# A change to a kernel

A Trainium2 kernel in Tile. Each change is traced through the code before it is run; then its result is given, and at the end why.

## The inputs

From the reference program:

~~~python
D_MODEL = 1024
BATCH = 1
SEQ = 1024
DEPTH = 1
N_META = 16
GRID_W = 64
EPS = 1e-6
MLA_HEADS = 8
MLA_NOPE = 128
MLA_ROPE = 64
MLA_V = 128
MLA_Q_RANK = 256
MLA_KV_RANK = 256
MLA_WIDTH = MLA_HEADS * MLA_V
ROPE_BASE = 10000.0
Q_BLOCK = 128
NA_HEADS = 16
NA_HEAD_DIM = 64
NA_WIDTH = NA_HEADS * NA_HEAD_DIM
NA_WIN_R = 8
NA_WIN_C = 16
D_INNER = MLA_WIDTH + NA_WIDTH
IN_SIZES = (MLA_Q_RANK, MLA_KV_RANK, MLA_ROPE, MLA_WIDTH, NA_WIDTH, NA_WIDTH, NA_WIDTH, NA_WIDTH)
D_IN_PROJ = sum(IN_SIZES)
kernel_name = "hybrid_mla_neighbourhood_attention_encoder_layer"
_drawn_inputs = setup_inputs
def setup_inputs(seed: int = 0) -> dict:
    key = jax.random.key(seed)
    ks = jax.random.split(key, 20)
    f32 = jnp.float32
    def nrm(k, shape, scale):
        return jax.random.normal(k, shape, f32) * scale
    def gain(k, shape):
        return 1.0 + 0.05 * jax.random.normal(k, shape, f32)
    return {
        "x": jax.random.normal(ks[0], (BATCH, SEQ, D_MODEL), f32),
        "meta_tokens": nrm(ks[1], (N_META, D_MODEL), 1.0),
        "norm_w": gain(ks[2], (DEPTH, D_MODEL)),
        "w_in": nrm(ks[3], (DEPTH, D_MODEL, D_IN_PROJ), D_MODEL ** -0.5),
        "q_lat_norm_w": gain(ks[4], (DEPTH, MLA_Q_RANK)),
        "kv_lat_norm_w": gain(ks[5], (DEPTH, MLA_KV_RANK)),
        "w_uq": nrm(ks[6], (DEPTH, MLA_Q_RANK, MLA_HEADS * (MLA_NOPE + MLA_ROPE)), MLA_Q_RANK ** -0.5),
        "w_ukv": nrm(ks[7], (DEPTH, MLA_KV_RANK, MLA_HEADS * (MLA_NOPE + MLA_V)), MLA_KV_RANK ** -0.5),
        "mla_qn_w": gain(ks[8], (DEPTH, MLA_NOPE)),
        "mla_qpe_w": gain(ks[9], (DEPTH, MLA_ROPE)),
        "mla_kn_w": gain(ks[10], (DEPTH, MLA_NOPE)),
        "mla_kpe_w": gain(ks[11], (DEPTH, MLA_ROPE)),
        "na_q_norm_w": gain(ks[12], (DEPTH, NA_HEAD_DIM)),
        "na_k_norm_w": gain(ks[13], (DEPTH, NA_HEAD_DIM)),
        "na_rel_bias": nrm(ks[14], (DEPTH, NA_HEADS, 2 * NA_WIN_R - 1, 2 * NA_WIN_C - 1), 0.5),
        "na_meta_bias": nrm(ks[15], (DEPTH, NA_HEADS, N_META), 0.5),
        "w_out": nrm(ks[16], (DEPTH, D_INNER, D_MODEL), D_INNER ** -0.5),
    }
def setup_inputs(seed=0):
    import zlib
    import numpy as np
    out = dict(_drawn_inputs(seed))
    spreads = {}
    factors = {'norm_w': 7.907,
     'q_lat_norm_w': 8.0,
     'kv_lat_norm_w': 8.0,
     'mla_qn_w': 8.0,
     'mla_qpe_w': 8.0,
     'mla_kn_w': 8.0,
     'mla_kpe_w': 8.0,
     'na_q_norm_w': 8.0,
     'na_k_norm_w': 8.0,
     'na_meta_bias': 5.907}
    for name, (base, spread) in spreads.items():
        noise = np.random.default_rng([zlib.crc32(name.encode()), seed]).standard_normal(out[name].shape)
        drawn = base * np.exp(spread * noise) if base else spread * noise
        out[name] = jnp.asarray(drawn.astype(out[name].dtype))
    for name, factor in factors.items():
        out[name] = (out[name] * factor).astype(out[name].dtype)
    return out
~~~

## The kernel

This version passes the check below. Parts that the changes do not touch are left out, as marked.

~~~python
from contextlib import ExitStack
import numpy as np
import concourse.bass as bass
import concourse.tile as tile
from concourse import mybir
from concourse._compat import with_exitstack
from concourse.masks import make_identity
F32 = mybir.dt.float32
F32R = mybir.dt.float32r
AF = mybir.ActivationFunctionType
ALU = mybir.AluOpType
AX = mybir.AxisListType
PSUM = bass.MemoryType.PSUM
DRAM = bass.MemoryType.DRAM
P = 128
D = 1024
NC = D // P
NT = 8
NM = 16
H = 8
NPAIR = 8
ROWS, COLS = 16, 64
# ... lines 23 to 28 left out
WI = 400
WE = 272
KS = 144
L = 1040
# ... lines 33 to 38 left out
def hybrid_layer(ctx, tc, x, meta, norm_w, w_na, w_g, w_lat, lat_w, w_uq, w_ukv, vec128, qpe_w, kpe_w,
                 na_w, rel_bias, meta_bias, w_out, c_rope, c_ropem, c_sel, c_rowmask, c_imask, out):
    nc = tc.nc
    ctx.enter_context(tc.manual_schedule(engines={mybir.EngineType.PE}))
    V, S, G, T = nc.vector, nc.scalar, nc.gpsimd, nc.tensor
    const = ctx.enter_context(tc.tile_pool(name="const", bufs=1))
    dram = ctx.enter_context(tc.tile_pool(name="dram", bufs=1, space=DRAM))
# ... lines 46 to 53 left out
    def load_bc(ap, n, name, pool=const):
        t = pool.tile([P, n], F32, name=name)
        nc.sync.dma_start(t, bass.AP(tensor=ap.tensor, offset=ap.offset, ap=[[0, P], [1, n]]))
        return t
    base_d = dram.tile([16, P, NB * ROWS], F32, name="base_d")
    g_d = dram.tile([16, P, D], F32, name="g_d")
    y_d = dram.tile([16, P, D], F32, name="y_d")
    small = ctx.enter_context(tc.tile_pool(name="small", bufs=6))
    def rstd(ss, n, cnt, np_=P):
        v = small.tile([P, n], F32, name="rs_v", tag=f"rs_v{n}")[:np_]
        y = small.tile([P, n], F32, name="rs_y", tag=f"rs_y{n}")[:np_]
        t = small.tile([P, n], F32, name="rs_t", tag=f"rs_t{n}")[:np_]
        if isinstance(cnt, float):
            G.tensor_scalar(v, ss, cnt, EPS, op0=ALU.mult, op1=ALU.add)
        else:
            G.tensor_tensor(v, ss, cnt[:np_], op=ALU.mult)
            G.tensor_scalar(v, v, EPS, None, op0=ALU.add)
        G.tensor_tensor(y, v, mhalf[:np_, :n], op=ALU.pow)
        G.tensor_tensor(t, y, y, op=ALU.mult)
        G.tensor_tensor(t, t, v, op=ALU.mult)
        G.tensor_scalar(t, t, -0.5, 1.5, op0=ALU.mult, op1=ALU.add)
        G.tensor_tensor(y, y, t, op=ALU.mult)
        return y
    def lo_of(dst, src, hi, eng=V):
        eng.tensor_tensor(dst, src, f(hi), op=ALU.subtract)
    def mm(o, l, r, start, stop):
# ... lines 80 to 88 stand in the diff
    hTl = hp.tile([P, NC, D], F32R, name="hTl")
    hM = hp.tile([P, NC, NM], F32R, name="hM")
    hMl = hp.tile([P, NC, NM], F32R, name="hMl")
    def bank(tag):
        return psA.tile([P, 512], F32, name=f"ps_{tag}", tag=tag)
    def h_of(t, lo):
# ... lines 95 to 110 stand in the diff
    def proj(acc, t, w, s0, s1, c0=0, c1=NC):
        for c in range(c0, c1):
            for a, b in ((0, 0), (0, 1), (1, 0)):
                mm(acc, h_of(t, a)[:, c, :], w[b](c)[:, s0:s1],
                   c == 0 and a == 0 and b == 0, c == NC - 1 and a == 1)
    gctx = ExitStack()
    gp = gctx.enter_context(tc.tile_pool(name="gp", bufs=2))
# ... lines 118 to 129 stand in the diff
        r = rstd(ss, 1, 1.0 / D, n)
        h = sp.tile([P, D], F32, name="h", bufs=3)[:n]
        V.scalar_tensor_tensor(h, xt, r[:, 0:1], nwb[:n], op0=ALU.mult, op1=ALU.mult)
        hn[t] = h
    def h_tr(t):
        n = P if t < NT else NM
        h = hn.pop(t)
        for hf in range(2):
            ps = bank("tr" if hf else "o").rearrange("p (c q) -> p c q", c=4)[:, :, :n]
            for c in range(4):
                tr(ps[:, c, :], h[:, (hf * 4 + c) * P:(hf * 4 + c + 1) * P])
            cs = slice(hf * 4, hf * 4 + 4)
            dh = hT[:, cs, t * P:(t + 1) * P] if t < NT else hM[:, cs, :]
            dl = hTl[:, cs, t * P:(t + 1) * P] if t < NT else hMl[:, cs, :]
            S.copy(dh, ps)
            lo_of(dl, ps, dh)
    def gate(blk, w, s0, hf):
        acc = bank("acc" if hf else "s")
        ts_ = slice(hf * 512, hf * 512 + 512)
        for c in range(NC):
            mm(acc, w[0](c)[:, s0:s0 + P], hT[:, c, ts_], c == 0, False)
            mm(acc, w[0](c)[:, s0:s0 + P], hTl[:, c, ts_], False, False)
            mm(acc, w[1](c)[:, s0:s0 + P], hT[:, c, ts_], False, c == NC - 1)
        th = gp.tile([P, 512], F32, name="th")
        S.activation(th, acc, AF.Tanh, scale=0.5)
# ... lines 155 to 170 stand in the diff
    gate(1, gw, P, 0)
    h_tr(6)
    h_tr(7)
    gate(2, gw, 2 * P, 0)
    h_tr(NT)
    for b in range(3):
        gate(b, gw, b * P, 1)
    sel = load(c_sel, [120, ROWS, P], "sel", sp1)
    selr = sp1.tile([120, ROWS, P], F32R, name="selr")
    S.copy(selr, sel)
    rmask = load(c_rowmask, [P, ROWS], "rmask", sp1)
    rb = sp1.tile([120, 16, NB], F32, name="rb")
# ... lines 183 to 185 left out
    rbh = sp1.tile([120, 16, NB], F32R, name="rbh")
    rbl = sp1.tile([120, 16, NB], F32R, name="rbl")
    S.copy(rbh, rb)
    lo_of(rbl, rb, rbh)
    base = sp1.tile([P, 16, NB, ROWS], F32, name="base")
    def bias_rows(rk):
        ps = bank("tr" if rk % 2 else "o")[:, :384].rearrange("p (h b) -> p h b", h=16)
# ... lines 193 to 195 left out
    for gr in range(1, 6):
        gw = g_load(gr)
# ... lines 198 to 210 left out
    np1 = nx.enter_context(tc.tile_pool(name="na1", bufs=1, reuse_waits="tile"))
    np2 = nx.enter_context(tc.tile_pool(name="na2", bufs=2, reuse_waits="tile"))
# ... lines 213 to 217 left out
    PT = {}
    for j in range(2):
        for k in ("hi", "lo"):
            PT[j, k] = np1.tile([P, 4 * 384], F32R, name=f"PT{j}{k}")
    st = {}
    def na_load(p):
        d = st[p] = {}
        d["w"] = w_load(lambda k: w_na[p, :, 2 * k:2 * k + 2, :], 384)
    def na_bias(p):
# ... lines 227 to 231 left out
        b7 = np2.tile([P, 2, WE], F32, name="b7", bufs=1)
        mb = metab[:, 2 * p:2 * p + 2, :]
        im = imask[:, None, :].to_broadcast([P, 2, WI])
        G.tensor_copy(b0[:, :, 0:128], bs[:, :, 128:256])
        G.tensor_copy(b0[:, :, 128:144], mb)
        G.tensor_copy(b0[:, :, 144:272], bs[:, :, 256:384])
        for o, bb, w in ((0, 0, 128), (144, 8, 128), (288, 16, 112)):
            G.tensor_tensor(bi[:, :, o:o + w], bs[:, :, bb * 16:bb * 16 + w], im[:, :, o:o + w], op=ALU.add)
        G.memset(bi[:, :, 128:144], NEG)
        G.tensor_copy(bi[:, :, 272:288], mb)
        G.tensor_copy(b7[:, :, 0:128], bs[:, :, 0:128])
        G.tensor_copy(b7[:, :, 128:144], mb)
        G.tensor_copy(b7[:, :, 144:272], bs[:, :, 128:256])
        d["bi"], d["b0"], d["b7"] = bi, b0, b7
    def v_split(dst, src, n):
        s2 = src.rearrange("p (j d) -> p j d", j=2)
        S.copy(dst[:n, 0:4:3, :], s2)
        lo_of(dst[:n, 1:3, :], s2, dst[:n, 0:4:3, :])
    def na_nat(src, n, width):
# ... lines 251 to 257 stand in the diff
        r = rstd(ss, g, 1.0 / 64, n)
        r3 = raw.rearrange("p (g d) -> p g d", g=g)
        V.tensor_tensor(r3, r3, r[:, :, None].to_broadcast([n, g, 64]), op=ALU.mult)
        return raw
    def kslot(d, k, t0, t1, meta_):
        a = d[k].rearrange("p (t k) -> p t k", k=KS)[:, t0:t1]
        return a[:, :, :NM] if meta_ else a[:, :, NM:]
    def na_meta(p):
        d = st[p]
        d["kT"] = np2.tile([P, NT * KS], F32R, name="kT")
        d["kTl"] = np2.tile([P, NT * KS], F32R, name="kTl")
        d["V"], d["q"], d["ql"], d["nat"] = {}, {}, {}, {}
        acc = bank("acc")
        proj(acc[:NM, :256], NT, d["w"], 128, 384)
        Vm = np2.tile([NM, 4, 64], F32R, name="Vm")
        v_split(Vm, acc[:NM, 128:256], NM)
        d["Vm"] = Vm
        d["natm"] = na_nat(acc[:NM, :128], NM, 128)
    def na_meta_tr(p):
        d = st[p]
        ps = bank("tr")
        tr(ps[:, :NM], d["natm"])
        pb = ps[:, None, :NM].to_broadcast([P, NT, NM])
        S.copy(kslot(d, "kT", 0, NT, True), pb)
        lo_of(kslot(d, "kTl", 0, NT, True), pb, kslot(d, "kT", 0, NT, True))
# ... lines 283 to 289 stand in the diff
        d = st[p]
        nat = d["nat"].pop(t)
        ps = bank("tr")
        tr(ps[:, :P], nat[:, :P])
        tr(ps[:, P:2 * P], nat[:, P:])
        qh = np2.tile([P, P], F32R, name="qh", bufs=4)
        ql = np2.tile([P, P], F32R, name="ql", bufs=4)
        kh, kl = kslot(d, "kT", t, t + 1, False)[:, 0], kslot(d, "kTl", t, t + 1, False)[:, 0]
        S.copy(kh, ps[:, P:2 * P])
        lo_of(kl, ps[:, P:2 * P], kh)
        S.activation(qh, ps[:, :P], AF.Copy, scale=qkwn)
        V.scalar_tensor_tensor(ql, ps[:, :P], qkwn, f(qh), op0=ALU.mult, op1=ALU.subtract)
        d["q"][t], d["ql"][t] = qh, ql
    def na_vp(p, t):
        d = st[p]
        vp = np2.tile([P, 4, 64], F32R, name="Vp", bufs=3)
        nc.sync.dma_start(f(vp[:NM]), f(d["Vm"]))
        nc.sync.dma_start(f(vp[NM:]), f(d["V"][t + 1][:112]))
# ... lines 308 to 310 left out
    def na_qk(p, t):
# ... lines 312 to 317 left out
        for j in range(2):
# ... lines 319 to 323 left out
            sb = np2.tile([P, WI], F32, name="s_sb", bufs=3)[:, :w]
# ... lines 325 to 331 left out
    def na_ptr(p, t, j):
        d = st[p]
        base_c = (t % 4) * 384
        sb = d["p", j]
        ps = bank("tr")
# ... lines 337 to 351 left out
    def na_pv(p, t):
# ... lines 353 to 378 left out
        if i == 3:
            y = np2.tile([P, 512], F32, name="y_na")
            for j in range(2):
                a, b = slice(64 * j, 64 * j + 64), slice(64 - 64 * j, 128 - 64 * j)
                S.copy(y[a], d["o"][j][b])
                V.tensor_tensor(y[a], y[a], d["o"][j][a], op=ALU.add)
            d["y"] = y
            gt = np2.tile([P, 512], F32, name="gt")
            nc.sync.dma_start(gt, g_d[8 + p, :, hf * 512:hf * 512 + 512])
            d["gt"] = gt
            r = small.tile([P, 4, 2], F32, name="nr", bufs=2)
            V.reciprocal(r, d["sum", hf])
            rw = np2.tile([P, 4, 2, 64], F32, name="nrw", bufs=1)
            V.tensor_copy(rw, r[:, :, :, None].to_broadcast([P, 4, 2, 64]))
            d["rw"] = rw
    def na_fin(p, hf):
        d = st[p]
        rp = bank("tr")
        for n in range(4):
            tr(rp[:, n * P:(n + 1) * P], d["rw"][:, n].rearrange("p a b -> p (a b)"))
        gt, y = d["gt"], d["y"]
# ... lines 400 to 418 stand in the diff
        if on(pr):
            proj(acc[:, :384], t, st[p]["w"], 0, 384, 0, 4)
        if on(b):
            na_pv(*divmod(b, NT))
        if on(a):
            na_ptr(*divmod(a, NT), 0)
        if on(pr):
            proj(acc[:, :384], t, st[p]["w"], 0, 384, 4, 6)
        if on(a):
# ... lines 428 to 443 stand in the diff
    lctx = ctx.enter_context(ExitStack())
    latp = lctx.enter_context(tc.tile_pool(name="latp", bufs=1, side="right", reuse_waits="tile"))
    mk = lctx.enter_context(tc.tile_pool(name="mk", bufs=2, side="right", reuse_waits="tile"))
    qlT = [latp.tile([P, 2, D], F32R, name=f"qlT{i}") for i in range(2)]
    klT = [latp.tile([P, 2, L], F32R, name=f"klT{i}") for i in range(2)]
    KH = latp.tile([P, L], F32R, name="KH")
    KL = latp.tile([P, L], F32R, name="KL")
    v128 = load(vec128, [P, 2], "v128", latp)
    qkw = latp.tile([P, 1], F32, name="qkw")
    V.tensor_tensor(qkw, v128[:, 0:1], v128[:, 1:2], op=ALU.mult)
    def rope_tab(dst, wb, cs, n, nt):
        for k in range(4):
            wi = (0, 1, 1, 0)[k]
            G.tensor_tensor(dst[:n, :nt, k, :], cs[:n, :nt, (0, 0, 2, 1)[k], :],
                            wb[:n, None, wi * 32:wi * 32 + 32].to_broadcast([n, nt, 32]), op=ALU.mult)
    def rope(dst, src, tab, n, nh):
        tmp = small.tile([P, nh, 64], F32, name="rope_t", tag=f"rope_t{nh}", bufs=2)[:n]
        tb = lambda k0, k1: tab[:, None, k0:k1, :].to_broadcast([n, nh, k1 - k0, 32])
        v4 = lambda a: a.rearrange("p h (k d) -> p h k d", d=32)
        G.tensor_tensor(v4(tmp)[:, :, 0:1, :], v4(src)[:, :, 1:2, :], tb(2, 3), op=ALU.mult)
        G.tensor_tensor(v4(tmp)[:, :, 1:2, :], v4(src)[:, :, 0:1, :], tb(3, 4), op=ALU.mult)
        G.tensor_tensor(v4(src), v4(src), tb(0, 2), op=ALU.mult)
        two = lambda a: a[:, :, None, :].to_broadcast([n, nh, 2, 64])
        G.tensor_tensor(dst, two(src), two(tmp), op=ALU.add)
    tabq = latp.tile([P, NT, 4, 32], F32, name="tabq")
    cnt = latp.tile([P, 2], F32, name="cnt")
    G.memset(cnt[:, 0:1], 1.0 / 256)
    G.memset(cnt[:, 1:2], 1.0 / 64)
    cq = latp.tile([P, 2, 2], F32, name="cq")
    G.memset(cq[:, :, 0:1], 1.0 / 128)
# ... lines 474 to 489 stand in the diff
        ts_ = slice(t * P, t * P + n)
        for c in range(2):
            mm(acc, lT[0][:, c, ts_], w[0][:, c, :], c == 0, False)
            mm(acc, lT[0][:, c, ts_], w[1][:, c, :], False, False)
            mm(acc, lT[1][:, c, ts_], w[0][:, c, :], False, c == 1)
    def kv_tile(h, t, bank):
        n = P if t < NT else NM
# ... lines 497 to 510 stand in the diff
        ps = bank("tr")[:, :n]
        tr(ps, st.pop(("kn", h, t)))
        kc = slice(t * P, t * P + n)
        kT = st["kT", h]
        S.copy(kT[0][:, kc], ps)
        lo_of(kT[1][:, kc], ps, kT[0][:, kc])
# ... lines 517 to 523 stand in the diff
        kpw = load_bc(kpe_w, 64, "kpw", l1)
        tabk = l1.tile([P, NT + 1, 4, 32], F32, name="tabk")
        rope_tab(tabk[:, NT:], kpw, csm, NM, 1)
        rope_tab(tabk, kpw, cs, P, NT)
        rope_tab(tabq, qpw, cs, P, NT)
        nats = {}
        def lat_nat(t, acc, q):
            n = P if t < NT else NM
            k = 1 if q else 2
            ss = small.tile([P, 2], F32, name="ssl")[:n, :k]
            sq = l2.tile([P, 320], F32, name="sql")[:n]
            S.activation(sq[:, :256], acc[:, :256], AF.Square, accum_out=ss[:, 0:1])
            if not q:
                S.activation(sq[:, 256:], acc[:, 256:], AF.Square, accum_out=ss[:, 1:2])
            r = rstd(ss, k, cnt[:, :k], n)
            nat = l2.tile([P, 320], F32, name="natl", bufs=3)[:n]
            V.tensor_scalar(nat[:, :256], acc[:, :256], r[:, 0:1], None, op0=ALU.mult)
            if not q:
                V.tensor_scalar(nat[:, 256:], acc[:, 256:], r[:, 1:2], None, op0=ALU.mult)
                kr = l2.tile([P, 1, 2, 64], F32, name="kr")[:n]
                rope(kr, nat[:, 256:].rearrange("p (h d) -> p h d", h=1), tabk[:n, t], n, 1)
                nats["r", t] = kr
            nats[q, t] = nat
        def lat_tr(t, q):
            n = P if t < NT else NM
            kc = slice(t * P, t * P + n)
            ps = bank("tr").rearrange("p (k n) -> p k n", k=4)[:, :, :n]
            nat = nats.pop((q, t))
            for k in range(2):
                tr(ps[:, k, :], nat[:, k * P:(k + 1) * P])
            if not q:
                tr(ps[:, 2, :], nats.pop(("r", t)).rearrange("p h k d -> p (h k d)"))
            dst = qlT if q else klT
            for k in range(2):
                w = lw[:, k + (0 if q else 2):][:, :1]
                S.activation(dst[0][:, k, kc], ps[:, k, :], AF.Copy, scale=w)
                V.scalar_tensor_tensor(dst[1][:, k, kc], ps[:, k, :], w, f(dst[0][:, k, kc]),
                                       op0=ALU.mult, op1=ALU.subtract)
            if not q:
# ... lines 563 to 603 stand in the diff
            s2 = sq.rearrange("p (h d) -> p h d", h=2)
            ss = small.tile([P, 2, 2], F32, name="mqss")
            V.tensor_reduce(ss[:, :, 0:1], s2[:, :, :P], axis=AX.X, op=ALU.add)
            V.tensor_reduce(ss[:, :, 1:2], s2[:, :, P:], axis=AX.X, op=ALU.add)
            r = rstd(ss.rearrange("p a b -> p (a b)"), 4, cq.rearrange("p a b -> p (a b)"))
# ... lines 609 to 615 stand in the diff
            raw, qr = st.pop(("qn", hp_, t))
            ps = mbank("tr").rearrange("p (k n) -> p k n", k=4)
# ... lines 618 to 624 stand in the diff
            lo_of(qs[64:, 2], ps[64:, 2:4, :], qs[64:, 2])
            st["q", hp_, t] = qs
        def m_qk(h, t, b):
            j = h % 2
            kT = st["kT", h]
            if b == 0:
                st["sb", h, t] = m2.tile([P, L], F32, name="m_sb", bufs=3)
                st["mx", h, t] = small.tile([P, 3], F32, name="mmx")
            qs = st["q", h // 2, t]
            c0, w = SB[b]
            s_ps = mbank("s")[:, :w]
            ks = slice(c0, c0 + w)
            mm(s_ps, qs[:, 0, j, :], kT[0][:, ks], True, False)
            mm(s_ps, qs[:, 0, j, :], kT[1][:, ks], False, False)
            mm(s_ps, qs[:, 1, j, :], kT[0][:, ks], False, False)
            mm(s_ps, qs[:, 2, j, :], KH[:, ks], False, False)
            mm(s_ps, qs[:, 2, j, :], KL[:, ks], False, True)
            V.tensor_scalar(st["sb", h, t][:, ks], s_ps, 1.0, LOW, op0=ALU.mult, op1=ALU.max,
                            accum_out=st["mx", h, t][:, b:b + 1])
        def m_exp(h, t):
            sb, mx = st["sb", h, t], st.pop(("mx", h, t))
            if t % 2 == 0:
                st["ms", h, t // 2] = small.tile([P, 2], F32, name="msum", bufs=3)
            nm = small.tile([P, 1], F32, name="mnm")
            nm2 = small.tile([P, 1], F32, name="mnm2")
            V.tensor_reduce(nm, mx, axis=AX.X, op=ALU.max)
            V.tensor_scalar(nm2, nm, -SCALE, None, op0=ALU.mult)
            S.activation(sb, sb, AF.Exp, scale=SCALE, bias=nm2, accum_out=st["ms", h, t // 2][:, t % 2:t % 2 + 1])
        def m_ptr(h, t, g):
            sb = st["sb", h, t]
            i = t % 2
            if i == 0 and g == 0:
# ... lines 657 to 674 stand in the diff
                st["o"] = mbank("o")[:, :256]
            o = st["o"]
            for k in range(k0, k1):
                n = P if k < NT else NM
                for a, b in ((0, 0), (0, 1), (1, 0)):
                    mm(o, Vt[:n, k, a, :], PTt[b][:n, k, :], k == 0 and a == 0 and b == 0, k == NT and a == 1)
            if k1 > NT:
                r = small.tile([P, 2], F32, name="mr", bufs=2)
                V.reciprocal(r, st.pop(("ms", h, blk)))
                rp = mbank("tr")[:, :256]
                for n in range(2):
                    tr(rp[:, n * P:(n + 1) * P], r[:, n:n + 1].to_broadcast([P, P]))
                qc = slice(blk * 256, blk * 256 + 256)
                gt = m2.tile([P, 256], F32, name="mgt")
                nc.sync.dma_start(gt, g_d[h, :, qc])
                V.tensor_tensor(gt, gt, rp, op=ALU.mult)
# ... lines 691 to 779 stand in the diff
    ang = np.arange(L, dtype=f32)[:, None] * inv[None, :].astype(f32)
    cos = np.cos(ang.astype(np.float64)).astype(f32)
    sin = np.sin(ang.astype(np.float64)).astype(f32)
    tab = np.stack([cos, sin, -sin], axis=1)
    real = tab[NM:].reshape(ROWS, COLS, 3, 32).transpose(1, 0, 2, 3).reshape(NT, P, 3, 32)
    c_rope = np.ascontiguousarray(real.transpose(1, 0, 2, 3))
    c_ropem = np.ascontiguousarray(tab[:NM].reshape(NM, 1, 3, 32))
    rq = np.arange(ROWS)
    r0 = np.clip(rq - WR // 2, 0, ROWS - WR)
# ... lines 789 to 809 left out
def _layout(a):
# ... lines 811 to 814 left out
    xs = a["x"][0].reshape(ROWS, COLS, D).transpose(1, 0, 2).reshape(ROWS * COLS, D)
    r = dict(
# ... lines 817 to 819 left out
        w_uq=a["w_uq"][0], w_ukv=a["w_ukv"][0],
# ... lines 821 to 830 left out
def kernel(**inputs):
# ... lines 832 to 836 left out
    for name in _ORDER:
        a = host[name]
        arrays[f"in_{name}_dram"] = a
        args.append(nc.dram_tensor(f"in_{name}_dram", a.shape, mybir.dt.from_np(a.dtype), kind="ExternalInput").ap())
    args.append(nc.dram_tensor("out_0_dram", (ROWS * COLS, D), F32, kind="ExternalOutput").ap())
# ... lines 842 to 846 left out
~~~

## The check

Each version is built for the chip and then run in the instruction-level simulator with its race detector on. The run must end, and the outputs must be finite and agree with the reference within bounds. A version can fail by a data race, a semaphore race, a deadlock, NaN or inf, wrong values, a read of memory that it has not written, or a refusal by the build. The simulator fills memory that was never written with NaN and refuses most reads of bytes that still belong to an earlier tile. Tile gives a tile its slot at its first write; tiles of one tag take their slots in the order in which the code first writes them, while other ready work may be reordered; a deadlock over slots is found when the kernel is built.

## Change 1, to the kernel above

~~~diff
--- before.py
+++ after.py
@@ -80,9 +80,9 @@
         T.matmul(o, lhsT=l, rhs=r, start=start, stop=stop, skip_group_check=True)
     def tr(o, i):
         T.transpose(out=o, in_=i, identity=ident[: i.shape[0], : i.shape[0]])
+    wp = ctx.enter_context(tc.tile_pool(name="wp", bufs=2))
     hctx = ctx.enter_context(ExitStack())
     hp = hctx.enter_context(tc.tile_pool(name="hp", bufs=1))
-    wp = hctx.enter_context(tc.tile_pool(name="wp", bufs=2))
     pctx = hctx.enter_context(ExitStack())
     psA = pctx.enter_context(tc.tile_pool(name="psA", bufs=2, space=PSUM))
     hT = hp.tile([P, NC, D], F32R, name="hT")
@@ -95,16 +95,19 @@
         if t == NT:
             return (hMl if lo else hM)
         return (hTl if lo else hT)[:, :, t * P:(t + 1) * P]
-    def w_load(src, width):
+    def w_split(src, width, engs=(G, G)):
+        wf = wp.tile([P, 2, 384], F32, name="wnf", bufs=2)[:, :, :width]
+        nc.sync.dma_start(wf, src)
+        wh = wp.tile([P, 2, 384], F32R, name="wnh", bufs=6)[:, :, :width]
+        wl = wp.tile([P, 2, 384], F32R, name="wnl", bufs=6)[:, :, :width]
+        S.copy(wh, wf)
+        for i in range(2):
+            lo_of(wl[:, i], wf[:, i], wh[:, i], engs[i])
+        return wh, wl
+    def w_load(src, width, engs=(G, G)):
         hi, lo = [], []
         for k in range(4):
-            wf = wp.tile([P, 2, 384], F32, name="wnf", bufs=2)[:, :, :width]
-            nc.sync.dma_start(wf, src(k))
-            wh = wp.tile([P, 2, 384], F32R, name="wnh", bufs=6)[:, :, :width]
-            wl = wp.tile([P, 2, 384], F32R, name="wnl", bufs=6)[:, :, :width]
-            S.copy(wh, wf)
-            for i in range(2):
-                lo_of(wl[:, i], wf[:, i], wh[:, i], G)
+            wh, wl = w_split(src(k), width, engs)
             hi.append(wh)
             lo.append(wl)
         return (lambda c: hi[c // 2][:, c % 2, :]), (lambda c: lo[c // 2][:, c % 2, :])
@@ -118,12 +121,14 @@
     sctx = ExitStack()
     sp = sctx.enter_context(tc.tile_pool(name="setup", bufs=2))
     sp1 = sctx.enter_context(tc.tile_pool(name="setup1", bufs=1))
-    nwb = load_bc(norm_w, D, "nwb", sp1)
-    hn = {}
+    hn, xs = {}, {}
+    def x_load(t):
+        n = P if t < NT else NM
+        xs[t] = sp.tile([P, D], F32, name="xt", bufs=4)[:n]
+        nc.sync.dma_start(xs[t], x[t * P:t * P + n, :] if t < NT else meta)
     def h_norm(t):
         n = P if t < NT else NM
-        xt = sp.tile([P, D], F32, name="xt", bufs=3)[:n]
-        nc.sync.dma_start(xt, x[t * P:t * P + n, :] if t < NT else meta)
+        xt = xs.pop(t)
         sq = sp.tile([P, D], F32, name="sq", bufs=1)[:n]
         ss = small.tile([P, 1], F32, name="ss1")[:n]
         S.activation(sq, xt, AF.Square, accum_out=ss)
@@ -155,16 +160,25 @@
         g2 = gp.tile([P, 512], F32, name="g2")
         V.scalar_tensor_tensor(g2, th, 1.0, acc, op0=ALU.add, op1=ALU.mult)
         nc.sync.dma_start(g_d[blk, :, ts_], g2)
-    def g_load(gr):
+    def g_load(gr, engs=(G, G)):
         w = min(384, 2048 - gr * 384)
-        return w_load(lambda k: w_g[:, 2 * k:2 * k + 2, gr * 384:gr * 384 + w], w)
+        return w_load(lambda k: w_g[:, 2 * k:2 * k + 2, gr * 384:gr * 384 + w], w, engs)
+    x_load(0)
+    x_load(1)
+    nwb = load_bc(norm_w, D, "nwb", sp1)
     h_norm(0)
-    gw = g_load(0)
-    for t in range(1, NT):
+    x_load(2)
+    h_norm(1)
+    x_load(3)
+    h_norm(2)
+    h_tr(0)
+    h_norm(3)
+    gw = g_load(0, (G, V))
+    for t in range(1, 4):
+        h_tr(t)
+    for t in range(4, NT + 1):
+        x_load(t)
         h_norm(t)
-    h_norm(NT)
-    for t in range(4):
-        h_tr(t)
     gate(0, gw, 0, 0)
     h_tr(4)
     h_tr(5)
@@ -251,7 +265,7 @@
         g = width // 64
         sq = np2.tile([P, 256], F32, name="sqn")[:n, :width]
         S.activation(sq, src, AF.Square)
-        raw = np2.tile([P, 256], F32, name="raw", bufs=3)[:n, :width]
+        raw = np2.tile([P, 256], F32, name="raw", bufs=4)[:n, :width]
         S.copy(raw, src)
         ss = small.tile([P, g], F32, name="ssn", tag=f"ssn{g}")[:n]
         V.tensor_reduce(ss, sq.rearrange("p (g d) -> p g d", g=g), axis=AX.X, op=ALU.add)
@@ -283,7 +297,7 @@
     def na_acc(p, t, acc):
         d = st[p]
         d["nat"][t] = na_nat(acc[:, :256], P, 256)
-        vt = np2.tile([P, 4, 64], F32R, name="Vt", bufs=7)
+        vt = np2.tile([P, 4, 64], F32R, name="Vt", bufs=8)
         v_split(vt, acc[:, 256:384], P)
         d["V"][t] = vt
     def na_tr(p, t):
@@ -400,19 +414,22 @@
         V.tensor_tensor(gt, gt, rp, op=ALU.mult)
         V.scalar_tensor_tensor(y, y, 0.5, gt, op0=ALU.mult, op1=ALU.mult)
         nc.sync.dma_start(y_d[8 + p, :, hf * 512:hf * 512 + 512], y)
-    LEAD = 4
+    LEAD = 5
     NSTEP = NPAIR * NT
     na_load(0)
     na_bias(0)
-    for g in range(-LEAD, NSTEP + 1):
+    for g in range(-LEAD, NSTEP + 2):
         a, b, pr = g, g - 1, g + LEAD
         on = lambda s: 0 <= s < NSTEP
         if on(pr):
             p, t = divmod(pr, NT)
             if t == 0:
                 na_meta(p)
-            if t == 3 and p + 1 < NPAIR:
-                na_load(p + 1)
+            if t == 3:
+                if p + 1 < NPAIR:
+                    na_load(p + 1)
+                else:
+                    wk = w_load(lambda k: w_lat[:, 2 * k:2 * k + 2, 256:576], 320)
             acc = bank("acc")
         if on(a):
             na_qk(*divmod(a, NT))
@@ -428,16 +445,16 @@
             na_ptr(*divmod(a, NT), 1)
         if on(pr):
             proj(acc[:, :384], t, st[p]["w"], 0, 384, 6, 8)
-        if on(pr - 1):
-            na_tr(*divmod(pr - 1, NT))
+        if on(pr - 2):
+            na_tr(*divmod(pr - 2, NT))
         if on(pr):
             na_acc(p, t, acc)
-            if t == 0:
+            if t == 1:
                 na_meta_tr(p)
             if t == 7 and p + 1 < NPAIR:
                 na_bias(p + 1)
-        if on(b) and b % 4 == 3:
-            na_fin(b // NT, b % NT // 4)
+        if on(b - 1) and (b - 1) % 4 == 3:
+            na_fin((b - 1) // NT, (b - 1) % NT // 4)
         if on(a + 1) and not edge((a + 1) % NT):
             na_vp(*divmod(a + 1, NT))
     nx.close()
@@ -474,16 +491,11 @@
     G.memset(cq[:, :, 1:2], 1.0 / 64)
     lw = load(lat_w, [P, 4], "lw", latp)
     st = {}
-    def split2(pool, src, width, name, bufs):
-        wf = pool.tile([P, 2, width], F32, name=name + "f", bufs=1)
-        nc.sync.dma_start(wf, src)
-        wh = pool.tile([P, 2, width], F32R, name=name + "h", bufs=bufs)
-        wl = pool.tile([P, 2, width], F32R, name=name + "l", bufs=bufs)
-        S.copy(wh, wf)
-        lo_of(wl, wf, wh, G)
-        return wh, wl
     def kv_load(h):
-        st["ukv", h] = split2(mk, w_ukv[:, h * 256:h * 256 + 256].rearrange("(c p) n -> p c n", p=P), 256, "ukv", 2)
+        st["ukv", h] = w_split(w_ukv[:, h * 256:h * 256 + 256].rearrange("(c p) n -> p c n", p=P), 256)
+    def q_load(hp_):
+        st["uq", hp_] = w_split(w_uq[:, hp_ * 384:hp_ * 384 + 384].rearrange("(c p) n -> p c n", p=P), 384)
+    def kv_alloc(h):
         st["kT", h] = [mk.tile([P, L], F32R, name=f"mkT{i}") for i in range(2)]
         st["V", h] = mk.tile([P, NT + 1, 2, P], F32R, name="mV")
     def lat_proj(acc, lT, t, w, n):
@@ -497,14 +509,15 @@
         acc = bank("acc")[:n, :256]
         lat_proj(acc, klT, t, st["ukv", h], n)
         vt = st["V", h][:n, t]
+        kn = mk.tile([P, P], F32, name="mkn", bufs=5)[:n]
+        S.copy(kn, acc[:, :P])
+        S.copy(vt[:, 0, :], acc[:, P:])
+        lo_of(vt[:, 1, :], acc[:, P:], vt[:, 0, :])
         sq = mk.tile([P, P], F32, name="msq")[:n, :P]
         ss = small.tile([P, 1], F32, name="mss")[:n]
-        S.activation(sq, acc[:, :P], AF.Square, accum_out=ss)
-        S.copy(vt[:, 0, :], acc[:, P:])
-        lo_of(vt[:, 1, :], acc[:, P:], vt[:, 0, :])
+        S.activation(sq, kn, AF.Square, accum_out=ss)
         r = rstd(ss, 1, 1.0 / 128, n)
-        kn = mk.tile([P, P], F32, name="mkn")[:n]
-        S.activation(kn, acc[:, :P], AF.Copy, scale=r[:, 0:1])
+        V.tensor_scalar(kn, kn, r[:, 0:1], None, op0=ALU.mult)
         st["kn", h, t] = kn
     def kv_tr(h, t, bank):
         n = P if t < NT else NM
@@ -517,7 +530,7 @@
     with ExitStack() as lx:
         l1 = lx.enter_context(tc.tile_pool(name="lat1", bufs=1, reuse_waits="tile"))
         l2 = lx.enter_context(tc.tile_pool(name="lat2", bufs=2, reuse_waits="tile"))
-        wk = w_load(lambda k: w_lat[:, 2 * k:2 * k + 2, 256:576], 320)
+        wq = w_load(lambda k: w_lat[:, 2 * k:2 * k + 2, 0:256], 256)
         cs = load(c_rope, [P, NT, 3, 32], "cs", l1)
         csm = load(c_ropem, [NM, 1, 3, 32], "csm", l1)
         qpw = load_bc(qpe_w, 64, "qpw", l1)
@@ -563,41 +576,57 @@
                 S.copy(KH[:, kc], ps[:, 2, :])
                 lo_of(KL[:, kc], ps[:, 2, :], KH[:, kc])
         kv_load(0)
+        kv_alloc(0)
         order = [NT] + list(range(NT))
-        for i in range(NT + 2):
-            if i <= NT:
-                t = order[i]
-                n = P if t < NT else NM
-                acc = bank("acc")[:n, :320]
-                proj(acc, t, wk, 0, 320)
-                lat_nat(t, acc, False)
-            if i:
-                lat_tr(order[i - 1], False)
-        wq = w_load(lambda k: w_lat[:, 2 * k:2 * k + 2, 0:256], 256)
+        for i in range(NT + 1):
+            t = order[i]
+            acc = bank("acc")[:P if t < NT else NM, :320]
+            proj(acc, t, wk, 0, 320)
+            lat_nat(t, acc, False)
+            if i >= 2:
+                lat_tr(order[i - 2], False)
+        q_load(0)
+        kv_load(1)
         for i in range(NT + 2):
             if i < NT:
                 acc = bank("s")[:, :256]
                 proj(acc, i, wq, 0, 256)
                 lat_nat(i, acc, True)
-            if i <= NT:
-                kv_tile(0, i, bank)
-            if 1 <= i:
-                kv_tr(0, i - 1, bank)
-            if 1 <= i <= NT:
-                lat_tr(i - 1, True)
+            if i < 2:
+                lat_tr(order[NT - 1 + i], False)
+            else:
+                for t in ((0, 1), (2,), (3,), (4,), (5,), (6, 7), (8,), ())[i - 2]:
+                    kv_tile(0, t, bank)
+            if i >= 4:
+                for t in ((0, 1), (2,), (3,), (4,), (5,), (6, 7))[i - 4]:
+                    kv_tr(0, t, bank)
+            if i >= 2:
+                lat_tr(i - 2, True)
+        kv_tr(0, 8, bank)
     hctx.close()
+    mqp = ctx.enter_context(tc.tile_pool(name="mqp", bufs=10, reuse_waits="tile"))
+    def y_tiles():
+        hl = []
+        for i in range(2):
+            hl.append([mqp.tile([P, 6, P], F32R, name=f"ymq{i}{k}", tag="mq") for k in range(3)])
+        return hl
+    def y_split(hl, t, pool, tag, bufs):
+        for k, (a, b) in enumerate(((0, 6), (6, 12), (12, 16))):
+            yf = pool.tile([P, 6, P], F32, name="yf", tag=tag, bufs=bufs)[:, :b - a]
+            nc.sync.dma_start(yf, y_d[a:b, :, t * P:(t + 1) * P].rearrange("k p n -> p k n"))
+            S.copy(hl[0][k][:, :b - a], yf)
+            lo_of(hl[1][k][:, :b - a], yf, hl[0][k][:, :b - a])
+        return [lambda k, i=i: hl[i][k // 6][:, k % 6, :] for i in range(2)]
     with ExitStack() as mx_:
         m2 = mx_.enter_context(tc.tile_pool(name="m2", bufs=2, reuse_waits="tile"))
         mps = mx_.enter_context(tc.tile_pool(name="mps", bufs=2, space=PSUM, reuse_waits="tile"))
         def mbank(tag):
-            return mps.tile([P, 512], F32, name=f"mps_{tag}", tag=tag, bufs={"s": 3, "o": 1}.get(tag, 2))
-        def q_load(hp_):
-            st["uq", hp_] = split2(m2, w_uq[:, hp_ * 384:hp_ * 384 + 384].rearrange("(c p) n -> p c n", p=P), 384, "uq", 1)
+            return mps.tile([P, 512], F32, name=f"mps_{tag}", tag=tag, bufs={"tr": 3, "o": 1, "acc": 1, "s": 3}.get(tag, 2))
         def q_tile(hp_, t):
             acc = mbank("acc")[:, :384]
             lat_proj(acc, qlT, t, st["uq", hp_], P)
             a2 = acc.rearrange("p (h d) -> p h d", h=2)
-            raw = m2.tile([P, 2, 192], F32, name="mqraw")
+            raw = m2.tile([P, 2, 192], F32, name="mqraw", bufs=3)
             S.copy(raw, a2)
             sq = m2.tile([P, 384], F32, name="mqsq", bufs=1)
             S.activation(sq, raw.rearrange("p h d -> p (h d)"), AF.Square)
@@ -609,7 +638,7 @@
             r = r.rearrange("p (a b) -> p a b", a=2)
             V.tensor_tensor(raw[:, :, P:], raw[:, :, P:], r[:, :, 1:2].to_broadcast([P, 2, 64]), op=ALU.mult)
             V.tensor_tensor(raw[:, :, :P], raw[:, :, :P], r[:, :, 0:1].to_broadcast([P, 2, P]), op=ALU.mult)
-            qr = m2.tile([P, 2, 2, 64], F32, name="mqr")
+            qr = m2.tile([P, 2, 2, 64], F32, name="mqr", bufs=3)
             rope(qr, raw[:, :, P:], tabq[:, t], P, 2)
             st["qn", hp_, t] = raw, qr
         def q_tr(hp_, t):
@@ -618,7 +647,7 @@
             for j in range(2):
                 tr(ps[:, j, :], raw[:, j, :P])
                 tr(ps[:, 2 + j, :], qr[:, j].rearrange("p k d -> p (k d)"))
-            qs = m2.tile([P, 3, 2, P], F32R, name="mq", bufs=10)
+            qs = mqp.tile([P, 3, 2, P], F32R, name="mq")
             S.activation(qs[:, 0], ps[:, 0:2, :], AF.Copy, scale=qkw)
             V.scalar_tensor_tensor(qs[:, 1], ps[:, 0:2, :], qkw, f(qs[:, 0]), op0=ALU.mult, op1=ALU.subtract)
             S.copy(qs[:, 2], ps[:, 2:4, :])
@@ -657,18 +686,19 @@
                 st["PT", h, t // 2] = [m2.tile([P, NT + 1, 2 * P], F32R, name=f"mPT{k}") for k in range(2)]
             PTt = st["PT", h, t // 2]
             qc = slice(i * P, (i + 1) * P)
-            if g < 2:
-                ps = mbank("tr").rearrange("p (k n) -> p k n", k=4)
-                for k in range(4):
-                    tr(ps[:, k, :], sb[:, (4 * g + k) * P:(4 * g + k + 1) * P])
-                dh, dl = (PTt[k][:, 4 * g:4 * g + 4, qc] for k in range(2))
-            else:
-                ps = mbank("tr")[:NM, :P]
-                tr(ps, sb[:, D:])
-                dh, dl = (PTt[k][:NM, NT, qc] for k in range(2))
-                del st["sb", h, t]
+            ps = mbank("tr").rearrange("p (k n) -> p k n", k=4)
+            for k in range(4):
+                tr(ps[:, k, :], sb[:, (4 * g + k) * P:(4 * g + k + 1) * P])
+            dh, dl = (PTt[k][:, 4 * g:4 * g + 4, qc] for k in range(2))
             S.copy(dh, ps)
             lo_of(dl, ps, dh)
+        def m_ptm(h, blk):
+            ps = mbank("tr")[:NM, :2 * P]
+            for i in range(2):
+                tr(ps[:, i * P:(i + 1) * P], st.pop(("sb", h, 2 * blk + i))[:, D:])
+            PTt = st["PT", h, blk]
+            S.copy(PTt[0][:NM, NT], ps)
+            lo_of(PTt[1][:NM, NT], ps, PTt[0][:NM, NT])
         def m_pv(h, blk, k0, k1):
             Vt, PTt = st["V", h], st["PT", h, blk]
             if k0 == 0:
@@ -691,89 +721,109 @@
                 y = m2.tile([P, 256], F32, name="m_y")
                 V.scalar_tensor_tensor(y, o, 0.5, gt, op0=ALU.mult, op1=ALU.mult)
                 nc.sync.dma_start(y_d[h, :, qc], y)
-        q_load(0)
         for t in range(4):
             q_tile(0, t)
-            if t:
-                q_tr(0, t - 1)
-        pend_kv, pend_q = [], [(0, 3)]
+            if t > 1:
+                q_tr(0, t - 2)
+        pend = [([], [(0, 2)]), ([], [(0, 3)])]
         NS = H * NT
-        for s in range(NS + 3):
+        wo, yT = {}, {}
+        for s in range(NS + 2):
             cur = s < NS
             h, t = divmod(s, NT)
+            if cur and t == 2 and h + 2 < H:
+                kv_load(h + 2)
+                if h % 2 == 0:
+                    q_load(h // 2 + 1)
             if cur and t == 0:
                 if h + 1 < H:
-                    kv_load(h + 1)
-                    if h % 2:
-                        q_load(h // 2 + 1)
+                    kv_alloc(h + 1)
             kv_now, q_now = [], []
+            if s == NS - 7:
+                for k in range(3):
+                    pieces = [w_split(w_out[k * P:(k + 1) * P, n * 512:n * 512 + 512].rearrange("p (c n) -> p c n", c=2), 256)
+                              for n in range(2)]
+                    wo[k] = [[pieces[n][i] for n in range(2)] for i in range(2)]
+            if s == NS - 2:
+                yT[0] = y_split(y_tiles(), 0, m2, "m_sb", 3)
             if cur and h + 1 < H:
-                kv_now = [(h + 1, k) for k in ((0,), (1,), (2,), (3,), (4,), (5, 6), (7, 8), ())[t]]
+                kv_now = [(h + 1, k) for k in ((), (0, 1), (2, 3), (4, 5), (6, 7), (8,), (), ())[t]]
                 if h % 2:
                     q_now = [(h // 2 + 1, t)]
             if s < 4:
                 q_now = [(0, s + 4)]
             prev = divmod(s - 1, NT) if 0 <= s - 1 < NS else None
+            pend_kv, pend_q = pend.pop(0)
+            kvl = list(kv_now)
             for b in range(3):
                 if cur:
                     m_qk(h, t, b)
-                if prev:
-                    m_ptr(*prev, b)
+                if b < 2 and kvl:
+                    kv_tile(*kvl.pop(0), mbank)
             if cur:
                 m_exp(h, t)
-            if s >= 2 and s % 2 == 0 and (s - 2) // 2 < NS // 2:
-                hh, bb = divmod((s - 2) // 2, NT // 2)
-                m_pv(hh, bb, 0, 5)
-            if s >= 3 and s % 2 == 1 and (s - 3) // 2 < NS // 2:
-                hh, bb = divmod((s - 3) // 2, NT // 2)
-                m_pv(hh, bb, 5, 9)
-            for x_ in pend_kv:
-                kv_tr(*x_, mbank)
-            for x_ in pend_q:
-                q_tr(*x_)
-            for x_ in kv_now:
-                kv_tile(*x_, mbank)
-            for x_ in q_now:
-                q_tile(*x_)
-            pend_kv, pend_q = kv_now, q_now
+            def trs():
+                for x_ in pend_kv:
+                    kv_tr(*x_, mbank)
+                for x_ in pend_q:
+                    q_tr(*x_)
+            if prev:
+                m_ptr(*prev, 0)
+            if s % 2 == 1:
+                if s >= 3:
+                    m_pv(*divmod((s - 3) // 2, NT // 2), 4, 9)
+                if prev:
+                    m_ptr(*prev, 1)
+                for x_ in q_now:
+                    q_tile(*x_)
+                trs()
+            else:
+                for x_ in q_now:
+                    q_tile(*x_)
+                if prev:
+                    m_ptr(*prev, 1)
+                trs()
+                if s >= 2:
+                    m_pv(*divmod((s - 2) // 2, NT // 2), 0, 4)
+                    m_ptm(*divmod((s - 2) // 2, NT // 2))
+            pend.append((kv_now, q_now))
     lctx.close()
     with ExitStack() as ox:
         o1 = ox.enter_context(tc.tile_pool(name="o1", bufs=1, reuse_waits="tile"))
         o2 = ox.enter_context(tc.tile_pool(name="o2", bufs=2, reuse_waits="tile"))
-        ops = ox.enter_context(tc.tile_pool(name="ops", bufs=4, space=PSUM, reuse_waits="tile"))
-        wh, wl = [], []
-        yh, yl = {}, {}
+        ops = ox.enter_context(tc.tile_pool(name="ops", bufs=8, space=PSUM, reuse_waits="tile"))
         def y_load(t):
-            yf = o2.tile([P, 16, P], F32, name="yf", bufs=1)
-            nc.sync.dma_start(yf, y_d[:, :, t * P:(t + 1) * P].rearrange("k p n -> p k n"))
-            yh[t] = o2.tile([P, 16, P], F32R, name="yh")
-            yl[t] = o2.tile([P, 16, P], F32R, name="yl")
-            S.copy(yh[t], yf)
-            lo_of(yl[t], yf, yh[t])
-        y_load(0)
-        for k in range(16):
-            wf = o2.tile([P, D], F32, name="wof")
+            hl = y_tiles() if t % 2 == 0 else [[o2.tile([P, 6, P], F32R, name=f"yo{i}{k}", bufs=1) for k in range(3)]
+                                               for i in range(2)]
+            yT[t] = y_split(hl, t, o2, "yf", 2)
+        def out_mm(t, k):
+            for a, b in ((0, 0), (0, 1), (1, 0)):
+                for n in range(2):
+                    mm(accs[t][n], yT[t][a](k), wo[k][b][n], k == 0 and a == 0 and b == 0, k == 15 and a == 1)
+        def out_end(t):
+            xt = o2.tile([P, D], F32, name="xo", bufs=1)
+            nc.sync.dma_start(xt, x[t * P:(t + 1) * P, :])
+            for n in range(2):
+                ns = slice(n * 512, n * 512 + 512)
+                V.tensor_tensor(xt[:, ns], accs[t][n], xt[:, ns], op=ALU.add)
+                nc.sync.dma_start(out[t * P:(t + 1) * P, ns], xt[:, ns])
+        y_load(1)
+        for k in range(3, 16):
+            wf = o2.tile([P, D], F32, name="wof", bufs=3)
             nc.sync.dma_start(wf, w_out[k * P:(k + 1) * P, :])
             a = o1.tile([P, D], F32R, name=f"woh{k}")
             b = o1.tile([P, D], F32R, name=f"wol{k}")
             S.copy(a, wf)
-            lo_of(b, wf, a)
-            wh.append(a)
-            wl.append(b)
+            lo_of(b, wf, a, G if k % 3 == 0 else V)
+            wo[k] = [(w[:, :512], w[:, 512:]) for w in (a, b)]
+        accs = {}
         for t in range(NT):
-            if t + 1 < NT:
-                y_load(t + 1)
-            xt = o2.tile([P, D], F32, name="xo", bufs=1)
-            nc.sync.dma_start(xt, x[t * P:(t + 1) * P, :])
-            accs = [ops.tile([P, 512], F32, name="oacc") for _ in range(2)]
+            accs[t] = [ops.tile([P, 512], F32, name="oacc") for _ in range(2)]
             for k in range(16):
-                for a, b in ((yh, wh), (yh, wl), (yl, wh)):
-                    for n in range(2):
-                        mm(accs[n], a[t][:, k, :], b[k][:, n * 512:n * 512 + 512],
-                           k == 0 and a is yh and b is wh, k == 15 and a is yl)
-            for n in range(2):
-                V.tensor_tensor(xt[:, n * 512:n * 512 + 512], accs[n], xt[:, n * 512:n * 512 + 512], op=ALU.add)
-            nc.sync.dma_start(out[t * P:(t + 1) * P, :], xt)
+                out_mm(t, k)
+            out_end(t)
+            if t + 2 < NT:
+                y_load(t + 2)
 def _tables():
     f32 = np.float32
     inv = f32(10000.0) ** (-(np.arange(0, 64, 2, dtype=f32) / f32(64)))
~~~

### Trace

1. The diff, in order.
- `wp` moves out of `hctx` into `ctx`, so it lives to the end. Tags `wnf` (2 slots) and `wnh`/`wnl` (6 each) are unchanged.
- `w_split` is factored out of `w_load`. `engs` chooses GpSimd or VectorE for the low parts.
- `x_load` is split from `h_norm`; `xt` goes from 3 to 4 slots, and the setup order changes.
- NA phase: `raw` 4, `Vt` 8, `LEAD` 5, transposes two steps late, `na_fin` one step later. `wk` is loaded at p=7, t=3.
- MLA latents: `split2` is gone, `kv_load`/`q_load` use `wp`, and `kv_alloc` is separate. `kv_tile` copies `kn` out first; `mkn` has 5 slots.
- Latent loops are reordered.
- New pool `mqp` (tag `mq`, 10 slots), shared with the y tiles. `mps` has tr 3, s 3, o 1, acc 1.
- `m_ptm` takes the meta columns. The main loop delays transposes by two steps through `pend`.
- Output phase: `w_out` rows 0 to 2 go through `wp`, y comes in thirds, `ops` has 8 banks.

2. Setup. Does every `h_norm(t)` find `xs[t]`? Loads 0 and 1 precede `h_norm(0)`; 2 and 3 precede their norms; 4 to 8 are loaded in the same trip. Tag `h` has 3 slots: h0, h1 and h2 are written, then `h_tr(0)` pops h0 before `h_norm(3)`. At t=4, h1 to h3 have been transposed. At the last trip 4, 5 and 6 are live, and `h_norm(7)` and `h_norm(8)` wait for `h_tr(4)` and `h_tr(5)`. Those need only `gate(0)` before them, which reads `hT` columns 0 to 511, written by `h_tr(0..3)`. No cycle there.

3. NA. With `LEAD` 5, is `nat` ready for `na_qk`? `na_tr(s)` runs at g = s-3, ahead of `na_qk(s)` at g = s. `raw` with 4 slots: the nats of steps pr-2, pr-1 and pr plus `natm` make 4. At pr with t=0, `natm` is written first while pr-2 and pr-1 are live; then `na_tr(pr-2)` precedes `na_acc`. At t=1, `natm`, pr-2 and pr-1 are live, and pr-2 is transposed before the new write. The count holds.

4. `wp` slots. `wk` at p=7, t=3 takes two free slots, then those that pair 7's last `proj` frees. `wq` follows: two slots, then `wk`'s first two after the ninth `proj`. `kv_load(0)` and `q_load(0)` take `wk`'s other two, and `kv_load(1)` takes the first of `wq`. Readers of each come after the releasing matmuls in PE order. At s=57 six pieces of `w_out` fill all six slots; `ukv` of head 7 was last read at s=53 and `uq` 3 at s=47, so they are free.

5. Space. In the main MLA phase `wp` 43008 + `mqp` 30720 + `mk` 38656 + `m2` 62656 + `latp` 45600 = 220640 bytes, beside `small` and `const`. This is above the 208 KiB that the Trainium skill's SBUF page calls usable. The passing code's latent phase already holds `hp` 66560 + `wp` 43008 + `mk` 47360 + `lat1` 8576 + `lat2` 7424 + `latp` 45600 = 218528 beside the same two pools. The limit in force must therefore be higher than 208 KiB. The new output phase holds 43008 + 30720 + 106496 + 40960 = 221184. The growth over the old peak is 2656 bytes. `const` and the builder call stand partly in left-out lines, so the total stays open.

6. `mkn` in the latent loop, 5 slots. Tiles written: i=2 (0,1), i=3 (2), i=4 (3), i=5 (4), i=6 (5), i=7 (6,7), i=8 (8). Transposes: i=4 (0,1), i=5 (2), i=6 (3), i=7 (4), i=8 (5), i=9 (6,7), then 8. The largest live count before a trip's transposes is four. It fits, and all nine are released before the main loop's uses.

7. `mkn` in the main loop. The schedule is `((), (0, 1), (2, 3), (4, 5), (6, 7), (8,), (), ())[t]`. `pend` starts with two entries and each step appends one, so work of step s is transposed at s+2. Trips by hand for head 1:
- s=1: kn 0 and 1 written. Live 2.
- s=2: kn 2 and 3 written; the popped entry is step 0's, which holds no kv tile. Live 4.
- s=3: `kv_tile(1,4)` after b=0 takes the fifth slot. `kv_tile(1,5)` after b=1 needs a sixth.

The popped entry at s=3 is step 1's, tiles 0 and 1. So `S.copy(kn, acc[:, :P])` for tile 5 must wait until `kv_tr(1,0)` or `kv_tr(1,1)` has read its kn. Is that only a delay?

8. What does PE do between the two? The `manual_schedule` over PE keeps its written order. After `kv_tile(1,5)`'s matmuls come `m_qk` b=2, then, s being odd, `m_ptr(*prev, 0)`, `m_pv(0,0,4,9)`, `m_ptr(*prev, 1)`, then `for x_ in q_now: q_tile(*x_)`, and only then `trs()`. At s=3, `if s < 4: q_now = [(0, s + 4)]` gives `q_tile(0,7)`. That begins with `acc = mbank("acc")[:, :384]`, and tag `acc` has `"acc": 1`.

The one bank belongs to `kv_tile(1,5)` until all its readers are done. One reader is the blocked `S.copy(kn, acc[:, :P])`. So:
- `q_tile(0,7)`'s first matmul waits for the bank;
- the bank waits for the copy into kn of tile 5;
- that copy waits for an `mkn` slot;
- the slot waits for `kv_tr(1,0)`'s transpose, which stands behind `q_tile(0,7)` on PE.

Could another slot free up? kn of tiles 0 to 4 are each read last by their own `kv_tr`, none earlier than this `trs()`. Could ScalarE reorder round it? Reordering runs other ready work, but the copy needs the slot whatever runs first. The cycle is closed. The old order ran `kv_tr` before `q_tile`, with at most two kn tiles live before their transposes.

9. Does it recur? At s=11, 27 and 43 (h odd, t=3), `q_now` is non-empty as well and the same order holds. At even steps such as s=12 (t=4), tiles 2 to 7 make six live, and `q_tile` again precedes `trs()`.

10. Remaining places, briefly. `mq`: at s=62 the six y tiles need slots, and q tiles 6 and 7 of pair 3 remain, so eight are free. `m_sb`: yf passes through the one free slot while sb of 60 and 61 wait for `m_ptm` at s=62; its copies need no later PE work. `y_split` for t=0 reads y_d of head 7 block 0, stored at s=59. PSUM: 3+3+1+1 = 8 banks. `wo` for k below 3 gives a moving operand [128, 2, 256] against a 512-column output; the element counts agree, and the Trainium skill allows 512 moving columns.

11. Weighing. The slot cycle at s=3 rests on printed lines alone and exists on every schedule that keeps PE's order. Space is the one other doubt, with a small growth over a peak that builds. The forecast is a deadlock over the `mkn` slots and the single `acc` bank, found when the kernel is built.

Verdict before the run: it deadlocks (chance of passing: 4 in 100).

### Result

The version deadlocked.

~~~text
DeadlockException: Deadlock detected!
Tile wnf_14518 (needed by I-14519, InstDMACopy from kernel.py::100) is waiting for a slot of tag 'wnf' (without tag= or offset=, a tile's tag is its name) of pool 'wp' (bufs=2); all of that tag's slots are held by wnf_12610, wnf_13460.
Tile wnh_12612 (needed by I-12614, InstTensorCopy from kernel.py::103) is waiting for a slot of tag 'wnh' (without tag= or offset=, a tile's tag is its name) of pool 'wp' (bufs=6); all of that tag's slots are held by wnh_10586, wnh_10593, wnh_11547, wnh_12605, wnh_9555, wnh_9562.
Tile mkn_10796 (needed by I-10797, InstTensorCopy from kernel.py::513) is waiting for a slot of tag 'mkn' (without tag= or offset=, a tile's tag is its name) of pool 'mk' (bufs=5); all of that tag's slots are held by mkn_10466, mkn_10497, mkn_10614, mkn_10645, mkn_10765.
Tile mps_acc_10867 (needed by I-10868, InstMatmult from kernel.py::80) is waiting for a slot of tag 'acc' of pool 'mps' (bufs=1); all of that tag's slots are held by mps_acc_10789.
Tile mgt_11500 (needed by I-11501, InstDMACopy from kernel.py::719) is waiting for a slot of tag 'mgt' (without tag= or offset=, a tile's tag is its name) of pool 'm2' (bufs=2); all of that tag's slots are held by mgt_11125, mgt_11282.
If the tiles on a line above must be live at the same time, raise bufs= for their tag or give some of them another tag.
  line 892, in kernel: with tile.TileContext(nc, schedule_with_timeline_sim=True) as tc:
~~~

## Trying a fix

Steps 7 and 8 found it: `mkn_10796` lacks a sixth slot, and `mps_acc_10867` waits on `mps_acc_10789`. Six `mkn` slots cure this. At s=9, `kv_tile(2,1)` needs the bank that `kv_tile(2,0)` holds until later `m_pv(0,3,4,9)` frees `mV`; one tile at t=1 cures that.

~~~diff
--- before.py
+++ after.py
@@ -510,5 +510,5 @@
         lat_proj(acc, klT, t, st["ukv", h], n)
         vt = st["V", h][:n, t]
-        kn = mk.tile([P, P], F32, name="mkn", bufs=5)[:n]
+        kn = mk.tile([P, P], F32, name="mkn", bufs=6)[:n]
         S.copy(kn, acc[:, :P])
         S.copy(vt[:, 0, :], acc[:, P:])
@@ -748,5 +748,5 @@
                 yT[0] = y_split(y_tiles(), 0, m2, "m_sb", 3)
             if cur and h + 1 < H:
-                kv_now = [(h + 1, k) for k in ((), (0, 1), (2, 3), (4, 5), (6, 7), (8,), (), ())[t]]
+                kv_now = [(h + 1, k) for k in ((), (0,), (1, 2), (3, 4), (5, 6), (7, 8), (), ())[t]]
                 if h % 2:
                     q_now = [(h // 2 + 1, t)]
~~~

Before `trs()`, live `mkn` tiles number 1, 3, 5, 6, 6 at t=1 to 5, so six slots suffice. The lone tile at t=1 lets PE reach `m_pv`, and tiles 7 and 8 are transposed at t=7, before the next head reads `kT`. The slot adds 512 bytes: 221152 in the MLA phase, below the output phase's 221184. The space limit, left-out lines and races that the deadlock hid remain open; a pass is likelier than not. Chance of passing: 80 in 100.

The patched version passed the check.

The run confirms that the two hunks together let the kernel build and pass the check; the patched version was not run on a chip. It does not test either hunk alone, so neither the sixth slot nor the new tile list is proven by itself, and the `mV` wait was never seen in a message. The patch cures the fault. It gives up 512 bytes, and tiles 1, 3, 5 and 7 are made one step later.

## Why change 1 failed

A tile's slot comes back when the tile's last read or write has run, and PE keeps its written order under `manual_schedule`. So a copy out of a PSUM bank must not need a slot whose release stands on PE behind the next matmul that wants that bank. Before the change `kv_tr` stood ahead of the trip's `kv_tile` and `q_tile` calls, and `acc` had two banks.

The same rule gives a second fault, by hand count and not by a message. `mV` has two slots. At s=9 the copy into `mV` for head 2 waits for head 0's slot, whose last reader is `m_pv(0,3,4,9)`, written after both `kv_tile` calls; the second call wants the `acc` bank that the first one holds. Before the change `m_pv` stood ahead of a trip's `kv_tile` calls, and the second bank let PE reach it.

On a chip. The build stops while the instructions are being ordered, so no program exists and nothing reaches a chip.

The trace in hindsight. Steps 7 and 8 decided the build's failure, and they hold. Step 10 looked at other places but did not count `mV`, whose wait at s=9 the first cycle would have hidden.

Step 5 left the space total open because of left-out lines. The patched version settles it for the build: by the printed tiles its output phase keeps the same 221184 bytes, and its main phase grows by 512 bytes to 221152. Step 9's later recurrences (s=11, 27, 43) were not reached, since the build stops at the first cycle.

To carry over. When a change delays the transposes or matmuls that free a tag's slots, moves the writes of that tag ahead of them, or gives a PSUM tag fewer banks, count the live tiles of the tag at each trip of the producing loop. Then check whether a later matmul or transpose on the ordered PE queue, placed before the freeing instruction, needs a PSUM bank held by the blocked copy while no other bank of its tag is free. Do the same for every other tile that is filled from that bank.
